# Two-layer trunk of gated attention and linear recurrence over 256 tokens

A Trainium2 kernel in Tile, and a series of changes to it. Each change is traced through the code, then its result is given.

The kernel runs 256 tokens of width 2048 through two layers and a final scaling, with the weights of `ws` streamed from DRAM in halves into the ring `raws`. `prepare` splits each half into a float32r high part on ScalarE and a low part on VectorE, and TensorE forms each product from high and low pieces. Chunks for which `_blockwise` holds go through `mm_s`, which makes seven block products from seven weight blocks; GpSimd forms four of those blocks as sums in `weight_sums`. Much of what follows a chunk's products runs as generators on `bg` and `side`, which `pump` and `beside` advance after each half and `require` steps until a key is set. Tile tracks data and slot dependencies, while `order` and `InTurn` add edges without semaphores that fix scheduling order.

## The inputs

The reference program's inputs, by name, type and shape:

~~~text
x: float32 [1, 256, 2048]
norm_g: float32 [2, 2048]
w_in: float32 [2, 2048, 12304]
i_bias: float32 [2, 8]
f_bias: float32 [2, 8]
qk_conv: float32 [2, 4, 2048]
head_norm_g: float32 [2, 2048]
lru_conv_w: float32 [2, 4, 2048]
lru_conv_b: float32 [2, 2048]
w_a: float32 [2, 8, 256, 256]
b_a: float32 [2, 2048]
w_x: float32 [2, 8, 256, 256]
b_x: float32 [2, 2048]
lam: float32 [2, 2048]
w_out: float32 [2, 4096, 2048]
final_g: float32 [2048]
~~~

## The kernel

This version passes the check below. Parts that the changes do not touch are left out, as marked.

~~~python
from collections import deque
from contextlib import ExitStack
import concourse.bass as bass
import concourse.tile as tile
from concourse import mybir
from concourse.masks import make_identity
from concourse._compat import with_exitstack
F32 = mybir.dt.float32
F32R = mybir.dt.float32r
AF = mybir.ActivationFunctionType
ALU = mybir.AluOpType
AX = mybir.AxisListType
PSUM = bass.MemoryType.PSUM
P = 128
D = 2048
T = 256
KT = D // P
DEPTH = 2
NH = 8
NG = 4
EPS = 1e-6
DK_SCALE = 128.0 ** -0.5
C_QK, C_V, C_O, C_Z, C_XB, C_ZB = 0, 2048, 4096, 6144, 8208, 10256
O_NG, O_HG, O_QKW, O_LW, O_LB, O_BA, O_BX, O_LAM, NPAR = 0, 16, 32, 96, 160, 176, 192, 208, 224
AHEAD = 3
SUMMED = 5
LANDING = 10.0
SENT, FETCHED, USED, ADDED = 2.5, 6.0, 4.0, 2.6
SETTLED = 4.0
FAR = 15.0
BORDER = 7
BLANKS = 7
RAW, SPLIT = 7296, 4608
FULL = 3.0
LAG = {"wH": 0, "wL": 1}
def _nunits(item):
    return {"in": 4, "out": 2, "gate": 1, "last": 8}[item[0]]
def _blockwise(item):
    return item[0] == "in" and item[2] in ("o", "v", "z") and (item[3] > 0 or item[2] == "z")
def _sequence():
    def halves(item):
        return [(item, j) for j in range(2 * _nunits(item))]
    def mixed(a, b):
        if not b:
            return a
        n, out = len(b) // len(a), []
        for i, h in enumerate(a):
            out += b[n * i : n * i + n] + [h]
        return out
# ... lines 50 to 70 left out
def _plan():
    return list(dict.fromkeys(item for item, _ in _sequence()))
def _blocks():
    at, n = {}, 0
    for item in _plan():
        for j in range(_nunits(item)):
            at[item, j] = n
            n += 1
    return at
def _by_channel(l, kind, g):
    return (l, kind, g) == (0, "zb", NG - 1)
@with_exitstack
def tile_trunk(ctx, tc, x, xt, par, gw, gb, ws, final_g, out):
    nc = tc.nc
    PE = nc.tensor
    done = {"wH": [], "wL": []}
    def order(ins, prev):
        tc.add_manual_dep(ins.ins, prev.ins.name,
                          mybir.DependencyInfo(mybir.DependencyClass.NoSync, mybir.DependencyReason.DATA),
                          reason="an order of the program")
    def paced(ins, prev):
        tc.add_manual_dep(ins.ins, prev.ins.name,
                          mybir.DependencyInfo(mybir.DependencyClass.Sync, mybir.DependencyReason.DATA),
                          reason="a transfer begun behind it")
    class Behind:
        def __init__(self, engine, key):
            self.engine, self.key = engine, key
        def __getattr__(self, name):
            f = getattr(self.engine, name)
            def g(*a, **k):
                ins = f(*a, **k)
                if st.get("behind"):
                    order(ins, done[self.key][-1 - LAG[self.key]])
                return ins
            return g
    class InTurn:
        def __init__(self, engine):
            self.engine = engine
        def __getattr__(self, name):
            f = getattr(self.engine, name)
            def g(*a, **k):
                ins = f(*a, **k)
                if "gq" in st:
                    order(ins, st["gq"])
                st["gq"] = ins
                return ins
            return g
    V, S, G = Behind(nc.vector, "wL"), Behind(nc.scalar, "wH"), InTurn(nc.gpsimd)
    const = ctx.enter_context(tc.tile_pool(name="const", bufs=1))
    raws = const.tile([P, RAW], F32, name="raws")
    highs, lows = (const.tile([P, SPLIT], F32R, name=n) for n in ("highs", "lows"))
    act = ctx.enter_context(tc.tile_pool(name="act", bufs=1))
    work = ctx.enter_context(tc.tile_pool(name="work", bufs=1))
    small = ctx.enter_context(tc.tile_pool(name="small", bufs=2))
    dram = ctx.enter_context(tc.tile_pool(name="dram", bufs=1, space=bass.MemoryType.DRAM))
    psum = ctx.enter_context(tc.tile_pool(name="psum", bufs=1, space=PSUM))
    st = {"lag": 0.0, "t": 0.0, "nprep": 0, "acc": 0, "aux": 0, "fr": False, "held": []}
    def aux(name):
        st["aux"] = 1 - st["aux"]
        return psum.tile([P, 512], F32, tag=f"aux{st['aux']}", name=name)
    def new_acc():
        st["acc"] = (st["acc"] + 1) % 3
        while st["acc"] in st["held"]:
            st["acc"] = (st["acc"] + 1) % 3
        return psum.tile([P, 2, 512], F32, tag=f"acc{st['acc']}", name="acc")
    blank = work.tile([P, T], F32, tag="blk", name="blank")
# ... lines 137 to 139 left out
    warm = const.tile([P, 1], F32, name="warm")
    S.copy(out=warm, in_=blank[:, 0:1])
    xd = [dram.tile([P, 2, 512], F32, name=f"x_d{c}") for c in range(4)]
    def new_x_acc():
        st["xa"] = [act.tile([P, 2, D // 2], F32, tag=f"xa{i}", name="x_acc") for i in range(2)]
    def xa(c, t=slice(0, 2), at=0, n=512):
        o = 512 * (c % 2) + at
        return st["xa"][c // 2][:, t, o : o + n]
    def load_x_acc():
        new_x_acc()
        for c in range(4):
            timed.append((st["n"] + 2 * c, lambda c=c: load_x_c(c)))
    def load_x_c(c):
        order(nc.sync.dma_start(out=xa(c), in_=xd[c]), st["ld"])
    def store_x(c):
        S.dma_start(out=xd[c], in_=xa(c))
# ... lines 156 to 159 left out
    pars = const.tile([P, DEPTH, NPAR], F32, name="pars")
    S.dma_start(out=pars[:, 0, 0:16], in_=par[:, 0:16])
    XTAGS = ("sA", "sC", "sD", "sE")
    def load_xt(c, b):
        if b == 0:
            xT_parts.append(work.tile([P, 4, T], F32, tag=XTAGS[c], name=f"xp{c}"))
        k = 4 * c + 2 * b
        nc.sync.dma_start(out=xT_parts[c][:, 2 * b : 2 * b + 2, :], in_=xtv[:, k : k + 2, :])
    def load_gw(l):
        gwr.append(work.tile([P, KT, 16], F32, tag="c4", name="gwr", bufs=2))
        nc.sync.dma_start(out=gwr[l], in_=gw[l])
# ... lines 171 to 179 left out
    def use_x(c):
        square_sum(c)
        store_x(c)
        if c == 3:
            st["x_in"] = True
    gbs = const.tile([NH, DEPTH, 2], F32, name="gbs")
    gwr = []
    ident = const.tile([P, P], F32, name="ident")
    make_identity(nc, ident)
    ones = const.tile([P, P], F32R, name="ones")
    G.memset(ones.bitcast(F32), 1.0)
    epst = const.tile([P, 1], F32, name="epst")
    G.memset(epst, EPS)
    def tt_(o, a, b, op):
        return V.tensor_tensor(out=o, in0=a, in1=b, op=op)
    def stt(o, a, s, b, op0, op1):
        return V.scalar_tensor_tensor(out=o, in0=a, scalar=s, in1=b, op0=op0, op1=op1)
    def ts_(o, a, s1, op0, s2=None, op1=None):
        if s2 is None:
            return V.tensor_scalar(out=o, in0=a, scalar1=s1, scalar2=None, op0=op0)
        return V.tensor_scalar(out=o, in0=a, scalar1=s1, scalar2=s2, op0=op0, op1=op1)
    def log1p_exp_half(x_, tl, behind=None):
        z = tl("z")
        i0 = stt(z, x_, -1.0, x_, ALU.mult, ALU.min)
        if behind is not None:
            order(i0, behind)
        S.activation(out=z, in_=z, func=AF.Exp)
        yield 0.25
# ... lines 208 to 225 left out
    sp4 = const.tile([P, DEPTH, 16], F32, name="sp4")
    sp8 = const.tile([P, DEPTH, 16], F32, name="sp8")
    lam = pars[:, :, O_LAM : O_LAM + 16]
    def lam_gen():
        lams = const.tile([P, 4, DEPTH, 16], F32, name="lams")
        def tl_lam(nm):
            return lams[:, "zdsn".index(nm)]
        ql = yield from log1p_exp_half(lam, tl_lam, st["split_end"])
        nl = tl_lam("n")
        ts_(nl, lam, -4.0, ALU.mult, 0.0, ALU.max)
        stt(sp4, ql, 8.0, nl, ALU.mult, ALU.add)
        ts_(sp8, sp4, -2.0, ALU.mult)
        yield 1.5
    bg = deque()
    timed = []
    def pump():
        i = 0
        while i < len(bg) and st["lag"] < FULL:
            try:
                c = next(bg[i])
            except StopIteration:
                del bg[i]
                continue
            if c is None:
                break
            if c == "wait":
                i += 1
            else:
                st["lag"] += c
    side = []
    def beside():
        for g in list(side):
            try:
                next(g)
            except StopIteration:
                side.remove(g)
    def before(t):
        return st["t"] < t and not st.get("forced")
    def pause(g, us, waits):
        t = st["t"] + us
        while before(t) if g < NG - 1 else waits > 0:
            waits -= 1
            yield "wait"
    def require(key):
        i = 0
        while key not in st:
            st["forced"] = True
            beside()
            i = step(i) if bg else 0
        st["forced"] = False
    def step(i):
        i %= len(bg)
        try:
            return i + 1 if next(bg[i]) == "wait" else 0
        except StopIteration:
            del bg[i]
            return 0
    def drain():
        i = 0
        st["forced"] = True
        while bg:
            i = step(i)
    halves = []
    seq, blocks = _sequence(), _blocks()
    def load_half(n, hf):
        lo, hi = hf["place"]
        raw = raws[:, lo : lo + 1024]
        (item, j), i = hf["at"], hf["i"]
        src = ws[blocks[item, j]]
        if n < 8:
            w = 512 if n < 2 else 1024
            load_xt(n // 2, i)
            for o in range(0, 1024, w):
                nc.sync.dma_start(out=raw[:, o : o + w], in_=src[:, 1024 * i + o : 1024 * i + o + w])
        elif hf["paired"] or hf["blocked"]:
            o, u = 1024 * (j % 2) + 512 * i, blocks[item, j // 2]
            st["ld"] = nc.sync.dma_start(out=raw.rearrange("p (s n) -> p s n", s=2),
                                         in_=ws[u : u + 3 : 2, :, o : o + 512].rearrange("s p n -> p s n"))
        else:
            st["ld"] = nc.sync.dma_start(out=raw, in_=src[:, 1024 * i : 1024 * i + 1024])
        if i == 1 and 3 <= n // 2 < 7:
            load_x(n // 2 - 3)
    def add_unit(mms, before=None, after=None, paired=False, own=None, blocked=False):
        halves.append([dict(i=i, mm=mms[i], split=None, paired=paired, own=own and own[i], blocked=blocked,
                            before=before if i == 0 else None, after=after if i == 1 else None) for i in range(2)])
    def weight_sums(hf):
        lo = hf["place"][0]
        b = raws[:, lo : lo + 1792].rearrange("p (b n) -> p b n", b=7)
        G.tensor_tensor(out=b[:, 4:6], in0=b[:, 0:4:3], in1=b[:, 1:2].to_broadcast([P, 2, 256]), op=ALU.add)
        G.tensor_tensor(out=b[:, 6], in0=b[:, 4], in1=b[:, 3], op=ALU.add)
        G.tensor_tensor(out=b[:, 1], in0=b[:, 6], in1=b[:, 2], op=ALU.add)
    def prepare(n, hf):
        if hf["i"] == 1 and 7 <= n < 15:
            use_x(n // 2 - 3)
        lo, hi = hf["place"]
        R = raws[:, lo:hi]
        if hf["own"]:
            H, L = hf["own"]()
        else:
            h0 = hf["hplace"][0]
            H, L = (t_[:, h0 : h0 + hi - lo] for t_ in (highs, lows))
        opening = n < 8
        chained = n > 8 and (hf["own"] or st.get("was own"))
        before_ = st.get("wH"), st.get("wL")
        for j, cs in enumerate((slice(0, 512), slice(512, 1024)) if opening else (slice(0, hi - lo),)):
            if opening:
                kt = 2 * n + j
                split_xT(0, kt // 4, xT_parts[n // 2][:, kt % 4 : kt % 4 + 1, :], (kt,), st.get("wH"))
            st["wH"] = S.copy(out=H[:, cs], in_=R[:, cs])
            st["wL"] = tt_(L[:, cs], R[:, cs], H.bitcast(F32)[:, cs], ALU.subtract)
        if chained:
            order(st["wH"], before_[0])
            order(st["wL"], before_[1])
        st["was own"] = hf["own"]
        hf["split"] = (H, L)
        st["lag"] += 2.0 if hf["blocked"] else 1.2
        for key in done:
            done[key].append(st[key])
    def mm_a(acc, aH, aL, k0, first, last, paired=False):
        def f(H, L):
            cols = "p (s k c) -> p k s c" if paired else "p (k c) -> p k c"
            Hv = H.rearrange(cols, k=2, **({"s": 2} if paired else {}))
            Lv = L.rearrange(cols, k=2, **({"s": 2} if paired else {}))
            a_H, a_L, ps = aH(), aL(), acc()
            for k in range(2):
# ... lines 351 to 358 left out
                for t, (a_, W, b, z) in turns:
                    o = ps[:, t, :].rearrange("p (s c) -> p s c", s=2) if paired else ps[:, t, :]
                    st["mm"] = PE.matmul(o, a_[:, kt, P * t : P * t + P], W[:, k], start=b, stop=z)
        return f
    def mm_s(l, box, kt):
        def x(r, c):
            return lambda: [st["x"][:, 8 * c + kt, a, P * r : P * r + P] for a in range(2)]
        def s(i):
            return lambda: [st["sums", l][i][:, a, kt] for a in range(2)]
        def f(H, L):
            if kt == 0:
                for k in "ab":
                    box[k] = new_acc()
                    st["held"].append(st["acc"])
            a, b = box["a"], box["b"]
            for A, w, bank, at in ((x(0, 0), 0, a[:, 0], 0), (x(0, 1), 2, a[:, 1], 0), (s(1), 6, a[:, 1], 1),
                                   (s(2), 5, b[:, 0], 0), (s(0), 4, b[:, 0], 1),
                                   (s(3), 3, b[:, 1], 0), (x(1, 1), 1, b[:, 1], 1)):
                o, cs = bank[:, 256 * at : 256 * at + 256], slice(256 * w, 256 * w + 256)
                aH, aL = A()
                PE.matmul(o, aH, H[:, cs], start=kt == 0 and at == 0, stop=False, skip_group_check=True)
                PE.matmul(o, aH, L[:, cs], start=False, stop=False, skip_group_check=True)
                st["mm"] = PE.matmul(o, aL, H[:, cs], start=False, stop=kt == 7, skip_group_check=True)
        return f
    def joined_blocks(box):
        st["held"].clear()
        a, b = box["a"], box["b"]
        res = work.tile([P, 2, 512], F32, tag="tok", name="res")
# ... lines 387 to 391 left out
        p1 = r[:, 3 * n : 4 * n]
        tt_(r[:, 0 : 2 * n].rearrange("p (s n) -> p s n", s=2), p2_p6, p1.unsqueeze(1).to_broadcast([P, 2, n]), ALU.add)
        tt_(r[:, 2 * n : 3 * n], r[:, n : 2 * n], p7, ALU.add)
        tt_(r[:, n : 2 * n], p5, r[:, n : 2 * n], ALU.subtract)
# ... lines 396 to 399 left out
    def mm_b(acc, k0, first, last):
# ... lines 401 to 412 left out
        return f
    def chunk_in(l, kind, g, postfn, beforefn=None):
        def make_acc():
            box = {}
            def acc():
                if "t" not in box:
                    box["t"] = new_acc()
                return box["t"]
            return acc
        paired = kind in ("qk", "xb", "zb")
        if _blockwise(("in", l, kind, g)):
            box = {}
            for u in range(4):
# ... lines 426 to 441 left out
    def bc(ap2, n):
        return ap2.unsqueeze(1).to_broadcast([P, n, T])
    def rms_stats(l):
        ss = st["ss"]
        ms = small.tile([P, 2], F32, tag="ms", name="ms")
        V.tensor_reduce(out=ms, in_=ss, axis=AX.X, op=ALU.add)
        rstd = small.tile([P, 2], F32, tag="rstd", name="rstd")
        S.activation(out=rstd, in_=ms, func=AF.Sqrt, bias=epst, scale=1.0 / D)
        V.reciprocal(out=rstd, in_=rstd)
        st["rstd", l] = rstd
        neg = small.tile([P, 2], F32, tag="neg", name="neg")
        ts_(neg, rstd, -1.0, ALU.mult)
        st["neg", l] = neg
    def rms_bcast(l):
        rstd = st["rstd", l]
        dg = work.tile([P, 2, 2, P], F32R, tag="sF", name="dg")
        for t in range(2):
            r_ = rstd[:, t : t + 1]
            order(ts_(dg[:, 0, t, :], ident, r_, ALU.mult), st["wL"])
            stt(dg[:, 1, t, :], ident, r_, dg.bitcast(F32)[:, 0, t, :], ALU.mult, ALU.subtract)
        yield None
        if l > 0:
            gates_mm(l)
        yield None
        ps = aux("ps_rb")
        for a in range(2):
            order(PE.matmul(ps[:, 0:T], ones, dg[:, a].rearrange("p t c -> p (t c)"), start=a == 0, stop=a == 1), st["mm"])
        yield None
        rb = small.tile([P, T], F32, tag="rb", name="rb", bufs=1)
        order(V.tensor_copy(out=rb, in_=ps[:, 0:T]), st["wL"])
        st["rb", l] = rb
    def new_ss():
        st["ss"] = small.tile([P, 2, 4], F32, tag="ss", name="ss", bufs=1)
    def square_sum(c):
        for t in range(2):
            junk = work.tile([P, 512], F32, tag="sF", name="junk")
            S.activation(out=junk, in_=xa(c, t), func=AF.Square,
                         accum_out=st["ss"][:, t, c : c + 1])
    def conv(x_, o, ct, wcol, l, bias):
        wv = pars[:, l, wcol : wcol + 4]
        if bias is None:
            S.activation(out=o[:, ct, :], in_=x_[:, ct, :], func=AF.Copy, scale=wv[:, 3:4])
        else:
            S.activation(out=o[:, ct, :], in_=x_[:, ct, :], func=AF.Identity, scale=wv[:, 3:4], bias=bias)
        for d in (1, 2, 3):
            stt(o[:, ct, d:T], x_[:, ct, 0 : T - d], wv[:, 3 - d : 4 - d], o[:, ct, d:T], ALU.mult, ALU.add)
    def new_tok():
        return work.tile([P, 4, 4, 2, 32], F32, tag="tok", name="tok")
    def by_block(tok, t):
        return tok[:, :, :, t, :].rearrange("p m c j -> p c m j")
    def to_channels(l, acc, back=G):
        require(("rstd", l))
        rstd = st["rstd", l]
        tok = new_tok()
        for t in range(2):
            S.activation(out=by_block(tok, t), in_=acc[:, t, :].rearrange("p (c m j) -> p c m j", c=4, m=4),
                         func=AF.Copy, scale=rstd[:, t : t + 1])
        return swapped(tok, back=back)
    def swapped(tok, blk=None, back=G):
# ... lines 501 to 503 left out
        if own_blk:
            blk = work.tile([P, 4, 256], F32, tag="blk", name="blk")
        st["lag"] += 1.2
        V.transpose(out=blk.rearrange("p m n -> p (m n)"), in_=tok.rearrange("p m c t j -> p (m c t j)"))
        moved = dram.tile([P, 4, 256], F32, tag="moved", name="moved", bufs=6)
        t0 = st["t"]
        sent = []
        def send():
            if not sent:
                sent.append(True)
                if st.get("send") is send:
                    del st["send"]
                for a in range(4):
                    nc.sync.dma_start(out=moved[:, a].rearrange("(m j) n -> j m n", m=4), in_=blk[32 * a : 32 * a + 32])
# ... lines 518 to 521 left out
        def landed(settle=USED):
# ... lines 523 to 528 left out
            fr = work.tile([P, 4, 4, 2, 32], F32, tag="fr", name="fr")
# ... lines 530 to 535 left out
    def taken():
        st["fr"] = False
    def pieces(fr):
        return fr.rearrange("p a c t i -> p (c t) a i")
    def whole(t_):
        return t_.rearrange("p c (t a i) -> p (c t) a i", t=2, a=4)
    def split_channels(fr, scale, H, L):
# ... lines 543 to 550 left out
    def joined(fr):
        ch = work.tile([P, 4, T], F32, tag="ch", name="ch")
        order(S.copy(out=whole(ch), in_=pieces(fr)), st["wH"])
        taken()
        return ch
    def evac_b(l, o, acc):
        require(("rb", l))
        nc.scalar.copy(out=o, in_=acc[:, :, 0:T])
        nc.vector.tensor_tensor(out=o, in0=o, in1=acc[:, :, T : 2 * T], op=ALU.add)
        nc.vector.tensor_tensor(out=o, in0=o, in1=bc(st["rb", l], 2), op=ALU.mult)
        st["lag"] += 1.2
    nG_d = [dram.tile([NH, T], F32, name=f"nG_d{l}") for l in range(DEPTH)]
    def gates(l):
        gr = gwr[l]
        st["gwp"] = []
        for i in range(2):
            gwp = act.tile([P, KT // 2, 104], F32R, tag=("yaH", "yaL")[i], name="gwp")
# ... lines 568 to 574 left out
    def gates_mm(l):
        ps = aux("ps_g")
        for kt in range(KT):
            gw_ = st["gwp"][kt // 8][:, kt % 8, :]
            m = PE.matmul(ps[0:104].rearrange("p (a t) -> p a t", a=2), gw_, st["x"][:, kt], start=kt == 0, stop=kt == KT - 1)
            if kt == 0:
                order(m, st["mm"])
        st["ps_g"] = ps
    def gates_gen(l):
        ps, rb = st["ps_g"], st["rb", l]
        scs = work.tile([P, 8, T], F32, tag="xcs", name="scs")
        def sc(nm):
            return scs[0:NH, "ifzsd".index(nm), :]
        def summed(o, t_, r):
            tt_(o, ps[r : r + 8, 0:T], rb[r : r + 8, :], ALU.mult)
            for q0, c0 in ((r, T), (64 + r, 0)):
                tt_(t_, ps[q0 : q0 + 8, c0 : c0 + T], rb[q0 : q0 + 8, :], ALU.mult)
                yield t_
# ... lines 593 to 603 left out
        Fc = sc("z")
        V.tensor_tensor_scan(out=Fc, data0=ones.bitcast(F32)[0:NH, 0:1].to_broadcast([NH, T]), data1=x_, initial=0.0, op0=ALU.mult, op1=ALU.add)
        sT = scs[0:64, 5, :]
        G.memset(sT, 0.0)
# ... lines 608 to 614 left out
        t0 = st["t"]
        while before(t0 + SENT):
            yield "wait"
        G.dma_start(out=nG_d[l], in_=nG)
# ... lines 619 to 623 left out
    def gates_tr(l):
        yield None
        yield None
        while ("nb", l, 0) not in st:
            yield "wait"
        sb = st["sb"]
        order(S.activation(out=sb[32:64], in_=sb[32:64], func=AF.Exp), st["wH"])
        sv = st["sb"].rearrange("p (t a i) -> p t a i", t=2, a=4)
        aT, em = at = [small.tile([P, 2, NH], F32, tag=f"at{q_}", name=f"at{q_}", bufs=1) for q_ in range(2)]
        for q_ in range(2):
            for a in range(4):
                cp = G.tensor_copy(out=at[q_][32 * a : 32 * a + 32], in_=sv[32 * q_ : 32 * q_ + 32, :, a, 0:NH])
                order(cp, st["nb", l, 0])
        st["aT", l], st["em", l] = aT, em
        yield 0.3
    def e_gen(l, g):
        while ("nG", l) not in st:
            yield "wait"
        while g > 0 and ("lru", l, g - 1) not in st:
            yield "wait"
        nb = work.tile([P, 2, T], F32, tag="sD", name="nb")
        src = nG_d[l][2 * g : 2 * g + 2, :].rearrange("h t -> (h t)").partition_broadcast(P)
        st["nb", l, g] = G.dma_start(out=nb.rearrange("p h t -> p (h t)"), in_=src)
        t0 = st["t"]
        while before(t0 + (LANDING if g > 0 else 1.6 * LANDING)) or ("aT", l) not in st:
            yield "wait"
        while (("ybT", l, g - 1) if g > 0 else ("sums made", l)) not in st:
            yield "wait"
        E = work.tile([P, 2, 384], F32, tag="sE", name="E")
        aT = st["aT", l]
# ... lines 654 to 657 left out
        yield 0.7
        order(S.activation(out=E, in_=E, func=AF.Exp), st["wH"])
        t0 = st["t"]
        while before(t0 + SENT):
            yield "wait"
        for h in range(2):
# ... lines 664 to 668 left out
    def mm3(o, aH, aL, bH, bL, first=True, last=True):
        PE.matmul(o, aH, bH, start=first, stop=False)
        PE.matmul(o, aH, bL, start=False, stop=False)
        PE.matmul(o, aL, bH, start=False, stop=last)
    def o_post(l, g, acc, sign="rstd"):
        if g > 0:
            require(("lru", l, g - 1))
        so = work.tile([P, 2, 512], F32, tag="sA", name="so")
        require(("rstd", l))
        rstd = st[sign, l]
        for t in range(2):
            S.activation(out=so[:, t, :], in_=acc[t], func=AF.Sigmoid, scale=rstd[:, t : t + 1])
        st["so", l, g] = so
    def v_post(l, g, acc):
        if g > 0:
            require(("lru", l, g - 1))
        vH = work.tile([P, 2, 2, 258], F32R, tag="sB", name="vH")
        vL = work.tile([P, 2, 2, 258], F32R, tag="sF", name="vL")
        require(("rstd", l))
        rstd = st["rstd", l]
        V.memset(vH.bitcast(F32)[:, :, :, 256:258], 1.0)
        V.memset(vL.bitcast(F32)[:, :, :, 256:258], 0.0)
        for t in range(2):
            av = acc[t].rearrange("p (h c) -> p h c", h=2)
            S.activation(out=vH[:, t, :, 0:256], in_=av, func=AF.Copy, scale=rstd[:, t : t + 1])
            stt(vL[:, t, :, 0:256], av, rstd[:, t : t + 1], vH.bitcast(F32)[:, t, :, 0:256], ALU.mult, ALU.subtract)
            st["lag"] += 0.75
        st["v", l, g] = (vH, vL)
    def qk_post(l, g, acc):
        bg.append(e_gen(l, g))
        landed = to_channels(l, acc)
        relaxed = 0 < g < NG - 1
        def gen():
            fr = yield from landed()
            while st.get("ch"):
                yield "wait"
            st["turning"] = st["ch"] = True
            ch = joined(fr)
            yield 0.3
            qc = work.tile([P, 4, T], F32, tag="c4", name="qc", bufs=2)
            sg = work.tile([P, 4, T], F32, tag="sC", name="qsg")
# ... lines 710 to 713 left out
            if relaxed:
                yield "wait"
            order(S.activation(out=sg, in_=qc, func=AF.Sigmoid), st["wH"])
            if relaxed:
                yield "wait"
            tt_(qc, qc, sg, ALU.mult)
            yield 1.2
            if relaxed:
                yield "wait"
            while ("aT", l) not in st:
                yield "wait"
            q = work.tile([P, 4, 2, T], F32R, tag="xcs", name="qks")
# ... lines 726 to 729 left out
            yield from pause(g, 7.0, 3)
            while any((k, l, g) not in st for k in ("E", "v", "so")) or st["ch"] or g < NG - 1 and before(st["ch_t"]):
                yield "wait"
            st["ch"] = True
            E, em, so, (vH, vL) = st["E", l, g], st["em", l], st["so", l, g], st["v", l, g]
            Pt = work.tile([P, 2, 384], F32, tag="ch", name="Pt")
# ... lines 736 to 752 left out
            PH = work.tile([P, 2, 384], F32R, tag="sD", name="PH")
            PL = work.tile([P, 2, 384], F32R, tag="sC", name="PL")
# ... lines 755 to 761 left out
            hh = work.tile([P, 2, 2, 256], F32, tag="sE", name="hh")
            mv = small.tile([P, 2, 2, 2], F32, tag="mv", name="mv", bufs=1)
            for h in range(2):
# ... lines 765 to 771 left out
                for t in range(2):
                    pn = pns[t]
                    dn = small.tile([P, 1], F32, tag="dn", name="dn")
# ... lines 775 to 778 left out
                    bs = small.tile([P, 6], F32, tag="bs", name="bs")
# ... lines 780 to 784 left out
            sd = small.tile([P, 2, 2], F32, tag="sd", name="sd", bufs=1)
# ... lines 786 to 794 left out
    def z_post(l, g, acc, sign="rstd"):
# ... lines 796 to 798 left out
        sz = work.tile([P, 2, 512], F32, tag="sC", name="sz")
        za = work.tile([P, 2, 512], F32, tag="sD", name="za")
# ... lines 801 to 804 left out
        yH = act.tile([P, 4, T], F32R, tag="yaH", name="yaH")
        yL = act.tile([P, 4, T], F32R, tag="yaL", name="yaL")
# ... lines 807 to 821 left out
    def xb_post(l, g, acc):
        landed = to_channels(l, acc)
        def gen():
# ... lines 825 to 830 left out
            xc = work.tile([P, 4, T], F32, tag="c4", name="xc", bufs=2)
# ... lines 832 to 838 left out
            xs = work.tile([P, 4, 2, T], F32R, tag="xcs", name="xcs")
# ... lines 840 to 846 left out
    def gate_half(l, g, which):
        def f(H, L):
# ... lines 849 to 851 left out
            o_t = work.tile([P, 4, T], F32, tag="sA" if which == 0 else "sB", name=f"gate{which}")
# ... lines 853 to 870 left out
    def gate_post(l, g):
        ending = g == NG - 1
        def gen():
# ... lines 874 to 877 left out
            Dt = work.tile([P, 4, T], F32, tag="sC", name="Dt")
# ... lines 879 to 889 left out
            a = work.tile([P, 4, T], F32, tag="sD", name="a")
# ... lines 891 to 912 left out
    def zb_post(l, g, acc):
        ending = (l, g) == (DEPTH - 1, NG - 1)
        landed = to_channels(l, acc, nc.sync if ending else G)
        def gen():
# ... lines 917 to 919 left out
            sg = work.tile([P, 4, T], F32, tag="sE", name="zsg")
# ... lines 921 to 928 left out
            zb = work.tile([P, 4, T], F32, tag="ch", name="zb")
            yH = act.tile([P, 4, T], F32R, tag="ybH", name="ybH")
            yL = act.tile([P, 4, T], F32R, tag="ybL", name="ybL")
# ... lines 932 to 942 left out
    def zb_post_c(l, g, acc, s_):
        if s_ == 0:
            require(("hz", l, g))
            st["zb", l, g] = work.tile([P, 4, T], F32, tag="sE", name="zb")
            yH = act.tile([P, 4, T], F32R, tag="ybH", name="ybH")
            yL = act.tile([P, 4, T], F32R, tag="ybL", name="ybL")
# ... lines 949 to 953 left out
        def gen():
            xc, _ = st["xc", l, g]
            sg = work.tile([P, 2, T], F32, tag="sF", name="zsg")
# ... lines 957 to 968 left out
    def split_xT(l, c, src, kts, behind=None):
        for j, kt in enumerate(kts):
            ng = pars[:, l, O_NG + kt : O_NG + kt + 1]
            xn = st["x_n"]
            i0 = S.activation(out=xn[:, kt, 0, :], in_=src[:, j, :], func=AF.Copy, scale=ng)
            if behind is not None:
                order(i0, behind)
            st["split_end"] = stt(xn[:, kt, 1, :], src[:, j, :], ng, xn.bitcast(F32)[:, kt, 0, :],
                                  ALU.mult, ALU.subtract)
    def new_xT():
        st["x_n"] = act.tile([P, KT, 2, T], F32R, tag="x", name="x_s")
    def gate_before(l, g):
        require(("xc", l, g))
        if g == NG - 1:
            load_x_acc()
    def out_chunk(l, g, c):
        box = {}
        def acc():
            if "t" not in box:
                box["t"] = new_acc()
            return box["t"]
        cs = slice(512 * c, 512 * c + 512)
        def postfn():
            ps = acc()
            if g < NG - 1:
                stage = work.tile([P, 2, 512], F32, tag="tok", name="stage")
# ... lines 995 to 1002 left out
            if c % 2:
                two = work.tile([P, 2, 1024], F32, tag="xcs", name="tokblk")
# ... lines 1005 to 1022 left out
            def split():
                fr = yield from landed(FETCHED)
                xn = st["x_n"][:, 4 * c : 4 * c + 4]
                split_channels(fr, pars[:, l + 1, O_NG + 4 * c : O_NG + 4 * c + 4], xn[:, :, 0, :], xn[:, :, 1, :])
                st["xT", l + 1, c] = True
                yield 1.2
            bg.appendleft(split())
        for half_src in range(2):
            key = ("ya", l, g) if half_src == 0 else ("yb", l, g)
            mms = [mm_a(acc, (lambda k=key: st[k][0]), (lambda k=key: st[k][1]), 2 * i,
                        half_src == 0 and i == 0, half_src == 1 and i == 1) for i in range(2)]
            ready = ("ybT" if half_src else "yT", l, g)
            add_unit(mms, before=lambda k=ready: require(k), after=postfn if half_src == 1 else None)
    def block_sums(l):
        sums = st["sums", l] = [act.tile([P, 2, 8, P], F32R, tag=f"xa{i}" if i < 2 else f"sums{i}", name="sums")
                                for i in range(4)]
        x_ = st["x"].bitcast(F32)
        def x(r, c):
            return lambda a: x_[:, 8 * c : 8 * c + 8, a, P * r : P * r + P]
        def s(i):
            return lambda a: sums[i].bitcast(F32)[:, a]
        for i, p, q, op in ((0, x(1, 0), x(1, 1), ALU.subtract), (1, s(0), x(0, 0), ALU.subtract),
                            (2, x(0, 0), x(1, 0), ALU.subtract), (3, x(0, 1), s(1), ALU.add)):
            t_ = work.tile([P, 8, P], F32, tag="sE", name="sum_t")
            for a, b, how in ((p(0), q(0), op), (t_, p(1), ALU.add), (t_, q(1), op)):
                G.tensor_tensor(out=t_, in0=a, in1=b, op=how)
                t0 = st["t"]
                while before(t0 + ADDED):
                    yield "wait"
            S.copy(out=sums[i][:, 0], in_=t_)
            tt_(sums[i][:, 1], t_, sums[i].bitcast(F32)[:, 0], ALU.subtract)
            yield 1.2
        st["sums made", l] = True
    def layer_start(l):
        def before(u):
            if l > 0:
                st["x"] = st["x_n"]
                require(("xT", l, u))
        return before
    def emit_in(l, kind, g):
        def first_gen(acc):
            gates(l)
            if l == 0:
                gates_mm(l)
            while "x_in" not in st:
                yield None
            rms_stats(l)
            o_post(l, g, (acc[:, 0, :], acc[:, 1, :]))
            side.append(block_sums(l))
            yield None
            yield None
            yield from rms_bcast(l)
            yield from gates_gen(l)
            yield from gates_tr(l)
            if l == 0:
                yield from lam_gen()
                st["sp"] = True
        posts = {"o": o_post, "v": v_post, "qk": qk_post, "xb": xb_post, "z": z_post,
                 "zb": zb_post_c if _by_channel(l, kind, g) else zb_post}
        if kind == "o" and g == 0:
            chunk_in(l, kind, g, lambda a: bg.append(first_gen(a)), layer_start(l))
        else:
            halved = kind in ("o", "v")
            chunk_in(l, kind, g, lambda a, *s_: posts[kind](l, g, (a[:, 0, :], a[:, 1, :]) if halved else a, *s_))
    def last_out(l, g):
        ov = out.rearrange("(tt p) c -> p tt c", p=P)
# ... lines 1089 to 1091 left out
        def load_fg():
            for i, tag in enumerate(("sA", "sC")):
                t_ = work.tile([P, 1024], F32, tag=tag, name=f"fg{i}")
                G.dma_start(out=t_, in_=final_g[1024 * i : 1024 * i + 1024].partition_broadcast(P))
                fg.append(t_)
        def acc(c, t):
            if (c, t) not in accs:
                if c < 3:
                    a = new_acc()
# ... lines 1101 to 1114 left out
        def mms(kp, c, t, H, L):
            products(acc(c, t), kp, t, H, L, slice(0, 512), kp == 0, kp == (1 if (c, t) == (3, 1) else 3))
        def add(c, t, ps, at=0):
            xs = xa(c, t, at, ps.shape[-1])
            tt_(xs, xs, ps, ALU.add)
            return xs
        def square(xs, t, slot):
            junk = work.tile([P, 512], F32, tag="sF", name="junk")
            S.activation(out=junk[:, 0 : xs.shape[-1]], in_=xs, func=AF.Square,
                         accum_out=st["ssf"][:, t, slot : slot + 1])
        def add_in(c, t):
            xs = add(c, t, acc(c, t))
            square(xs, t, c)
            if c < 3:
                G.tensor_tensor(out=xs, in0=xs, in1=fg[c // 2][:, 512 * (c % 2) : 512 * (c % 2) + 512], op=ALU.mult)
        def last_columns():
            for b in range(2):
                cs = slice(256 * b, 256 * b + 256)
                ps = new_acc()[:, 0, 0:256]
                for kp in (2, 3):
                    products(ps, kp, 1, *kept[kp][3], cs, kp == 2, kp == 3)
                square(add(3, 1, ps, 256 * b), 1, 3 + b)
        def finish(t):
            ms = small.tile([P, 1], F32, tag="ms", name="ms")
            V.tensor_reduce(out=ms, in_=st["ssf"][:, t, 0 : 4 + t], axis=AX.X, op=ALU.add)
            rs = small.tile([P, 1], F32, tag="rs", name="rs")
# ... lines 1141 to 1152 left out
        def half_fn(kp, c):
            def f(H, L):
                if kp == 0 and c == 0:
                    st["ssf"] = small.tile([P, 2, 5], F32, tag="ssf", name="ssf", bufs=1)
# ... lines 1157 to 1166 left out
                if c == 0:
                    early = small.tile([P, 1], F32, tag="early", name="early", bufs=1)
# ... lines 1169 to 1179 left out
        def own(c):
            def f():
                if c == 0:
                    st["own"] = act.tile([P, 4, 2, 2, 512], F32R, tag="x", name="w_own")
                return tuple(st["own"][:, c, i].rearrange("p s n -> p (s n)") for i in range(2))
            return f
# ... lines 1186 to 1205 left out
    def placed(key, size, within, sizes):
        at, held = 0, []
        for n, hf in enumerate(order_):
            w = sizes(hf)
            if not w:
                continue
            at = 0 if at + w > size else at
            hf[key] = (at, at + w)
            hf[within] = [m for m, lo, hi in held if lo < at + w and at < hi]
            held = [k for k in held if not (k[1] < at + w and at < k[2])] + [(n, at, at + w)]
            at += w
    placed("place", RAW, "free", lambda hf: 1792 if hf["blocked"] else 1024)
    placed("hplace", SPLIT, "hfree", lambda hf: 0 if hf["own"] else 1792 if hf["blocked"] else 1024)
    turn = [n for n, hf in enumerate(order_) if not hf["own"]]
    own_ = [n for n, hf in enumerate(order_) if hf["own"]]
    at = turn.index(own_[0] - 4) + 1
    for i, n in enumerate(own_):
        turn.insert(at + 2 * i, n)
    nload, nsum, nprep = 0, 0, 0
    for n, hf in enumerate(order_):
        st["n"] = n
        while nprep < len(turn):
            while nload < len(order_) and all(order_[k]["read"] for k in order_[nload]["free"]):
                load_half(nload, order_[nload])
                nload += 1
            while nsum < nload and nsum <= n + SUMMED:
                if order_[nsum]["blocked"]:
                    weight_sums(order_[nsum])
                nsum += 1
            m = turn[nprep]
            next_ = order_[m]
            if m >= nsum and not next_["own"]:
                break
            if not next_["own"] and (any(k >= n for k in next_["hfree"]) or sum(not h["own"] for h in order_[n:m]) > AHEAD):
                break
            st["behind"] = False
# ... lines 1242 to 1249 left out
        if hf["after"]:
            hf["after"]()
        while timed and timed[0][0] <= n:
            timed.pop(0)[1]()
        beside()
        pump()
        took = 2.46 if hf["blocked"] else 2.72
        st["lag"] = max(0.0, st["lag"] - took)
        st["t"] += took
    drain()
def _units():
    sl = lambda a, n: slice(a, a + n)
    units = []
    def chunk(l, kind, g):
        if kind in ("qk", "xb", "zb"):
            for s in range(2):
                if kind == "qk":
                    cs = [sl(256 * g + 128 * s, 128), sl(1024 + 256 * g + 128 * s, 128)]
                else:
                    cs = [sl((C_XB if kind == "xb" else C_ZB) + 512 * g + 256 * s, 256)]
                for u in range(2):
                    units.append([("w_in", l, (sl(1024 * u + 512 * i, 512), cs)) for i in range(2)])
        else:
            cs = [sl({"v": C_V, "o": C_O, "z": C_Z}[kind] + 512 * g, 512)]
            for u in range(4):
                units.append([("w_in", l, (sl(512 * u + 256 * i, 256), cs)) for i in range(2)])
    def out(l, g, c):
        for src in range(2):
            units.append([("w_out", l, (sl(2048 * src + 512 * g + 256 * i, 256), [sl(512 * c, 512)]))
                          for i in range(2)])
    for item in _plan():
        if item[0] == "in":
            chunk(*item[1:])
        elif item[0] == "gate":
            _, l, g = item
            units.append([(w, l, sl(2 * g, 2)) for w in ("w_a", "w_x")])
        elif item[0] == "out":
            out(*item[1:])
        else:
            _, l, g = item
            for kp in range(4):
                rows = sl(2048 * (kp // 2) + 512 * g + 256 * (kp % 2), 256)
                for c in (0, 2):
                    units.append([("w_out", l, (rows, [sl(512 * (c + i), 512)])) for i in range(2)])
    return units
def _layout(i):
    import numpy as np
    f = {k: np.asarray(v) for k, v in i.items()}
    def cols(a):
        return a.reshape(DEPTH, KT, P).transpose(2, 0, 1)
    def taps(a):
        return a.reshape(DEPTH, 4, KT, P).transpose(3, 0, 2, 1).reshape(P, DEPTH, KT * 4)
    par = np.concatenate([cols(f["norm_g"]), cols(f["head_norm_g"]), taps(f["qk_conv"]), taps(f["lru_conv_w"]),
                          cols(f["lru_conv_b"]), cols(f["b_a"]), cols(f["b_x"]), cols(f["lam"])], axis=2)
    x = f["x"].reshape(T, D)
    gw = f["w_in"][:, :, 8192:8208].reshape(DEPTH, KT, P, 16).transpose(0, 2, 1, 3)
    gb = np.stack([f["i_bias"], f["f_bias"]], axis=-1).transpose(1, 0, 2).reshape(NH, DEPTH * 2)
    units = _units()
    ws = np.empty((len(units), P, 2, 1024), np.float32)
    for n, u in enumerate(units):
        for i, (name, l, blocks) in enumerate(u):
            w = f[name][l]
            if name in ("w_a", "w_x"):
                piece = w[blocks].reshape(4, P, 256)
            else:
                rows, cols_ = blocks
                piece = np.concatenate([w[rows, c] for c in cols_], axis=1)
                piece = piece.reshape(-1, P, piece.shape[1])
            ws[n, :, i] = piece.transpose(1, 0, 2).reshape(P, 1024)
    return {"x": x, "xt": x.T, "par": par.reshape(P, DEPTH * NPAR), "gw": gw, "gb": gb,
            "ws": ws.reshape(len(units), P, 2048), "final_g": f["final_g"]}
def kernel(**inputs):
    import numpy as _np
# ... lines 1323 to 1328 left out
    for name, a in _layout(inputs).items():
        a = _np.ascontiguousarray(a)
        arrays[f"in_{name}_dram"] = a
        args.append(nc.dram_tensor(f"in_{name}_dram", a.shape, _mybir.dt.from_np(a.dtype), kind="ExternalInput").ap())
    args.append(nc.dram_tensor("out_0_dram", (T, D), _mybir.dt.from_np(_np.dtype("float32")), kind="ExternalOutput").ap())
# ... lines 1334 to 1338 left out
~~~

## The check

Each version is built for the chip and then run in the instruction-level simulator with its race detector on. The run must end, and the outputs must be finite and agree with the reference within bounds. A version can fail by a data race (a PSUM bank conflict among them), a semaphore race, a deadlock, NaN or inf, wrong values, a read of memory that it has not written, or a refusal by the build. The simulator fills memory that was never written with NaN and refuses most reads of bytes that still belong to an earlier tile. Tile gives a tile its slot at its first write; tiles of one tag take their slots in the order in which the code first writes them, while other ready work may be reordered; a deadlock over slots is found when the kernel is built.

## Change 1, to the kernel above

This one passes the check and is taken as given; some later changes start from it.

~~~diff
--- before.py
+++ after.py
@@ -236,7 +236,7 @@
         stt(sp4, ql, 8.0, nl, ALU.mult, ALU.add)
         ts_(sp8, sp4, -2.0, ALU.mult)
         yield 1.5
-    bg = deque()
+    bg, aside = deque(), []
     timed = []
     def pump():
         i = 0
@@ -252,13 +252,9 @@
                 i += 1
             else:
                 st["lag"] += c
-    side = []
-    def beside():
-        for g in list(side):
-            try:
-                next(g)
-            except StopIteration:
-                side.remove(g)
+    def beside(g):
+        aside.append(g)
+        bg.append(g)
     def before(t):
         return st["t"] < t and not st.get("forced")
     def pause(g, us, waits):
@@ -270,8 +266,7 @@
         i = 0
         while key not in st:
             st["forced"] = True
-            beside()
-            i = step(i) if bg else 0
+            i = step(i)
         st["forced"] = False
     def step(i):
         i %= len(bg)
@@ -297,7 +292,7 @@
             load_xt(n // 2, i)
             for o in range(0, 1024, w):
                 nc.sync.dma_start(out=raw[:, o : o + w], in_=src[:, 1024 * i + o : 1024 * i + o + w])
-        elif hf["paired"] or hf["blocked"]:
+        elif hf["paired"]:
             o, u = 1024 * (j % 2) + 512 * i, blocks[item, j // 2]
             st["ld"] = nc.sync.dma_start(out=raw.rearrange("p (s n) -> p s n", s=2),
                                          in_=ws[u : u + 3 : 2, :, o : o + 512].rearrange("s p n -> p s n"))
@@ -311,9 +306,9 @@
     def weight_sums(hf):
         lo = hf["place"][0]
         b = raws[:, lo : lo + 1792].rearrange("p (b n) -> p b n", b=7)
-        G.tensor_tensor(out=b[:, 4:6], in0=b[:, 0:4:3], in1=b[:, 1:2].to_broadcast([P, 2, 256]), op=ALU.add)
-        G.tensor_tensor(out=b[:, 6], in0=b[:, 4], in1=b[:, 3], op=ALU.add)
-        G.tensor_tensor(out=b[:, 1], in0=b[:, 6], in1=b[:, 2], op=ALU.add)
+        G.tensor_tensor(out=b[:, 4:6], in0=b[:, 1:3], in1=b[:, 0:1].to_broadcast([P, 2, 256]), op=ALU.add)
+        G.tensor_tensor(out=b[:, 6], in0=b[:, 4], in1=b[:, 2], op=ALU.add)
+        G.tensor_tensor(out=b[:, 0], in0=b[:, 6], in1=b[:, 3], op=ALU.add)
     def prepare(n, hf):
         if hf["i"] == 1 and 7 <= n < 15:
             use_x(n // 2 - 3)
@@ -371,9 +366,9 @@
                     box[k] = new_acc()
                     st["held"].append(st["acc"])
             a, b = box["a"], box["b"]
-            for A, w, bank, at in ((x(0, 0), 0, a[:, 0], 0), (x(0, 1), 2, a[:, 1], 0), (s(1), 6, a[:, 1], 1),
+            for A, w, bank, at in ((x(0, 0), 1, a[:, 0], 0), (x(0, 1), 3, a[:, 1], 0), (s(1), 6, a[:, 1], 1),
                                    (s(2), 5, b[:, 0], 0), (s(0), 4, b[:, 0], 1),
-                                   (s(3), 3, b[:, 1], 0), (x(1, 1), 1, b[:, 1], 1)):
+                                   (s(3), 2, b[:, 1], 0), (x(1, 1), 0, b[:, 1], 1)):
                 o, cs = bank[:, 256 * at : 256 * at + 256], slice(256 * w, 256 * w + 256)
                 aH, aL = A()
                 PE.matmul(o, aH, H[:, cs], start=kt == 0 and at == 0, stop=False, skip_group_check=True)
@@ -647,7 +642,7 @@
         t0 = st["t"]
         while before(t0 + (LANDING if g > 0 else 1.6 * LANDING)) or ("aT", l) not in st:
             yield "wait"
-        while (("ybT", l, g - 1) if g > 0 else ("sums made", l)) not in st:
+        while g > 0 and ("ybT", l, g - 1) not in st:
             yield "wait"
         E = work.tile([P, 2, 384], F32, tag="sE", name="E")
         aT = st["aT", l]
@@ -680,8 +675,7 @@
             S.activation(out=so[:, t, :], in_=acc[t], func=AF.Sigmoid, scale=rstd[:, t : t + 1])
         st["so", l, g] = so
     def v_post(l, g, acc):
-        if g > 0:
-            require(("lru", l, g - 1))
+        require(("lru", l, g - 1) if g > 0 else ("sums made", l))
         vH = work.tile([P, 2, 2, 258], F32R, tag="sB", name="vH")
         vL = work.tile([P, 2, 2, 258], F32R, tag="sF", name="vL")
         require(("rstd", l))
@@ -1043,7 +1037,7 @@
             return lambda a: sums[i].bitcast(F32)[:, a]
         for i, p, q, op in ((0, x(1, 0), x(1, 1), ALU.subtract), (1, s(0), x(0, 0), ALU.subtract),
                             (2, x(0, 0), x(1, 0), ALU.subtract), (3, x(0, 1), s(1), ALU.add)):
-            t_ = work.tile([P, 8, P], F32, tag="sE", name="sum_t")
+            t_ = work.tile([P, 8, P], F32, tag="sB", name="sum_t")
             for a, b, how in ((p(0), q(0), op), (t_, p(1), ALU.add), (t_, q(1), op)):
                 G.tensor_tensor(out=t_, in0=a, in1=b, op=how)
                 t0 = st["t"]
@@ -1068,7 +1062,6 @@
                 yield None
             rms_stats(l)
             o_post(l, g, (acc[:, 0, :], acc[:, 1, :]))
-            side.append(block_sums(l))
             yield None
             yield None
             yield from rms_bcast(l)
@@ -1077,6 +1070,7 @@
             if l == 0:
                 yield from lam_gen()
                 st["sp"] = True
+            beside(block_sums(l))
         posts = {"o": o_post, "v": v_post, "qk": qk_post, "xb": xb_post, "z": z_post,
                  "zb": zb_post_c if _by_channel(l, kind, g) else zb_post}
         if kind == "o" and g == 0:
@@ -1251,7 +1245,6 @@
             hf["after"]()
         while timed and timed[0][0] <= n:
             timed.pop(0)[1]()
-        beside()
         pump()
         took = 2.46 if hf["blocked"] else 2.72
         st["lag"] = max(0.0, st["lag"] - took)
@@ -1261,7 +1254,11 @@
     sl = lambda a, n: slice(a, a + n)
     units = []
     def chunk(l, kind, g):
-        if kind in ("qk", "xb", "zb"):
+        if _blockwise(("in", l, kind, g)):
+            at = {"v": C_V, "o": C_O, "z": C_Z}[kind] + 512 * g
+            for u in range(4):
+                units.append([("blocks", l, (256 * u + 128 * i, at)) for i in range(2)])
+        elif kind in ("qk", "xb", "zb"):
             for s in range(2):
                 if kind == "qk":
                     cs = [sl(256 * g + 128 * s, 128), sl(1024 + 256 * g + 128 * s, 128)]
@@ -1308,8 +1305,11 @@
     ws = np.empty((len(units), P, 2, 1024), np.float32)
     for n, u in enumerate(units):
         for i, (name, l, blocks) in enumerate(u):
-            w = f[name][l]
-            if name in ("w_a", "w_x"):
+            w = f["w_in" if name == "blocks" else name][l]
+            if name == "blocks":
+                r, c = blocks
+                piece = np.stack([w[r + a : r + a + P, c + b : c + b + 256] for a, b in ((0, 256), (0, 0), (1024, 256), (1024, 0))])
+            elif name in ("w_a", "w_x"):
                 piece = w[blocks].reshape(4, P, 256)
             else:
                 rows, cols_ = blocks
~~~

## Change 2, to the kernel above

~~~diff
--- before.py
+++ after.py
@@ -371,9 +371,9 @@
                     box[k] = new_acc()
                     st["held"].append(st["acc"])
             a, b = box["a"], box["b"]
-            for A, w, bank, at in ((x(0, 0), 0, a[:, 0], 0), (x(0, 1), 2, a[:, 1], 0), (s(1), 6, a[:, 1], 1),
+            for A, w, bank, at in ((x(0, 0), 1, a[:, 0], 0), (x(0, 1), 3, a[:, 1], 0), (s(1), 6, a[:, 1], 1),
                                    (s(2), 5, b[:, 0], 0), (s(0), 4, b[:, 0], 1),
-                                   (s(3), 3, b[:, 1], 0), (x(1, 1), 1, b[:, 1], 1)):
+                                   (s(3), 2, b[:, 1], 0), (x(1, 1), 0, b[:, 1], 1)):
                 o, cs = bank[:, 256 * at : 256 * at + 256], slice(256 * w, 256 * w + 256)
                 aH, aL = A()
                 PE.matmul(o, aH, H[:, cs], start=kt == 0 and at == 0, stop=False, skip_group_check=True)
~~~

The change renumbers four of the seven weight blocks that `mm_s` multiplies, leaving the load and the sums as they were. Two things are to be checked: whether each index `w` in `mm_s` names the block that `load_half` and `weight_sums` leave at that place in `raws`, and whether each product still pairs the operands that `joined_blocks` assumes when it combines the banks.

Write W(c, d) for channel half c and column half d. For a blocked half, `ws[u : u + 3 : 2, :, o : o + 512]` brings 512 columns from unit `u` and 512 from the unit 1024 channels further on. Places 0 to 3 of 256 columns in `raws` are therefore W(0,0), W(0,1), W(1,0), W(1,1). `weight_sums` puts W(0,0)+W(0,1) in 4, W(1,1)+W(0,1) in 5 and W(0,0)+W(0,1)+W(1,1) in 6. Its last line overwrites place 1 with the sum of all four blocks.

`mm_s` now has `(x(0, 0), 1, a[:, 0], 0)` and `(x(0, 1), 3, a[:, 1], 0)`. The first multiplies by the four-block sum and the second by W(1,1). Tokens 0 to 127 in the first 256 columns need x(0,0)·W(0,0) + x(0,1)·W(1,0), which `joined_blocks` forms by adding `p1` to `p2_p6`. Likewise `s(3)` now meets W(1,0) where it needs W(1,1), and `x(1, 1)` meets W(0,0) where it needs the four-block sum.

All seven places are written and in range, so nothing is refused: every blocked chunk gets finite but wrong numbers.

Verdict: it gives wrong values.

Result: the version gave wrong values.

~~~text
output 0 (1, 256, 2048): relative error 1.308e+00 (under 2e-2 is asked for); farthest at (0, 108, 250): 20.173664093017578 for -28.289796829223633
~~~

## Change 3, on top of change 1

~~~diff
--- before.py
+++ after.py
@@ -292,7 +292,7 @@
             load_xt(n // 2, i)
             for o in range(0, 1024, w):
                 nc.sync.dma_start(out=raw[:, o : o + w], in_=src[:, 1024 * i + o : 1024 * i + o + w])
-        elif hf["paired"]:
+        elif hf["paired"] or hf["blocked"]:
             o, u = 1024 * (j % 2) + 512 * i, blocks[item, j // 2]
             st["ld"] = nc.sync.dma_start(out=raw.rearrange("p (s n) -> p s n", s=2),
                                          in_=ws[u : u + 3 : 2, :, o : o + 512].rearrange("s p n -> p s n"))
@@ -306,9 +306,9 @@
     def weight_sums(hf):
         lo = hf["place"][0]
         b = raws[:, lo : lo + 1792].rearrange("p (b n) -> p b n", b=7)
-        G.tensor_tensor(out=b[:, 4:6], in0=b[:, 1:3], in1=b[:, 0:1].to_broadcast([P, 2, 256]), op=ALU.add)
-        G.tensor_tensor(out=b[:, 6], in0=b[:, 4], in1=b[:, 2], op=ALU.add)
-        G.tensor_tensor(out=b[:, 0], in0=b[:, 6], in1=b[:, 3], op=ALU.add)
+        G.tensor_tensor(out=b[:, 4:6], in0=b[:, 0:4:3], in1=b[:, 1:2].to_broadcast([P, 2, 256]), op=ALU.add)
+        G.tensor_tensor(out=b[:, 6], in0=b[:, 4], in1=b[:, 3], op=ALU.add)
+        G.tensor_tensor(out=b[:, 1], in0=b[:, 6], in1=b[:, 2], op=ALU.add)
     def prepare(n, hf):
         if hf["i"] == 1 and 7 <= n < 15:
             use_x(n // 2 - 3)
@@ -320,18 +320,12 @@
             h0 = hf["hplace"][0]
             H, L = (t_[:, h0 : h0 + hi - lo] for t_ in (highs, lows))
         opening = n < 8
-        chained = n > 8 and (hf["own"] or st.get("was own"))
-        before_ = st.get("wH"), st.get("wL")
         for j, cs in enumerate((slice(0, 512), slice(512, 1024)) if opening else (slice(0, hi - lo),)):
             if opening:
                 kt = 2 * n + j
                 split_xT(0, kt // 4, xT_parts[n // 2][:, kt % 4 : kt % 4 + 1, :], (kt,), st.get("wH"))
             st["wH"] = S.copy(out=H[:, cs], in_=R[:, cs])
             st["wL"] = tt_(L[:, cs], R[:, cs], H.bitcast(F32)[:, cs], ALU.subtract)
-        if chained:
-            order(st["wH"], before_[0])
-            order(st["wL"], before_[1])
-        st["was own"] = hf["own"]
         hf["split"] = (H, L)
         st["lag"] += 2.0 if hf["blocked"] else 1.2
         for key in done:
~~~

The change returns blocked halves to the strided two-unit load, restores the earlier block numbers in `weight_sums`, and drops the `chained` orders in `prepare`. Two things are to be checked: whether the strided read in `load_half` fetches the blocks that `_layout` stores in `ws` for a blocked unit, and whether the places where `weight_sums` reads and writes match the indices `w` in `mm_s`.

In the version it starts from, `_layout` stores half i of blocked unit v as four 256-column blocks of channel tile 2v+i: W(0,1), W(0,0), W(1,1), W(1,0), where W(c, d) is channel half c, column half d. The strided branch takes 512 columns at `o = 1024 * (j % 2) + 512 * i` from units `j // 2` and `j // 2 + 2`. For j=0, i=0 these are W(0,1) and W(0,0) of tile 0, then W(0,1) and W(0,0) of tile 4. That half is due tile 0's W(1,1) and W(1,0) in places 2 and 3; no block of channels 1024 and up arrives.

`weight_sums` now writes its four-block sum to place 1, while `mm_s` still has `(x(0, 0), 1, a[:, 0], 0)` and `(x(1, 1), 0, b[:, 1], 1)`. So x(0,0) would meet the sum where W(0,0) belongs, and x(1,1) a plain block, even with the right data. The load fault comes first, since the sums read what it left.

The dropped orders are `NoSync` edges and move no value. Every place is written, so the outputs are finite and wrong.

Verdict: it gives wrong values.

Result: the version gave wrong values.

~~~text
output 0 (1, 256, 2048): relative error 1.355e+00 (under 2e-2 is asked for); farthest at (0, 190, 613): 28.95123291015625 for -23.479326248168945
~~~

## Change 4, on top of change 1

~~~diff
--- before.py
+++ after.py
@@ -320,18 +320,12 @@
             h0 = hf["hplace"][0]
             H, L = (t_[:, h0 : h0 + hi - lo] for t_ in (highs, lows))
         opening = n < 8
-        chained = n > 8 and (hf["own"] or st.get("was own"))
-        before_ = st.get("wH"), st.get("wL")
         for j, cs in enumerate((slice(0, 512), slice(512, 1024)) if opening else (slice(0, hi - lo),)):
             if opening:
                 kt = 2 * n + j
                 split_xT(0, kt // 4, xT_parts[n // 2][:, kt % 4 : kt % 4 + 1, :], (kt,), st.get("wH"))
             st["wH"] = S.copy(out=H[:, cs], in_=R[:, cs])
             st["wL"] = tt_(L[:, cs], R[:, cs], H.bitcast(F32)[:, cs], ALU.subtract)
-        if chained:
-            order(st["wH"], before_[0])
-            order(st["wL"], before_[1])
-        st["was own"] = hf["own"]
         hf["split"] = (H, L)
         st["lag"] += 2.0 if hf["blocked"] else 1.2
         for key in done:
~~~

The change removes from `prepare` the `chained` orders that tied each split to the preceding one around halves with their own tile. Two things are to be checked: whether tracked dependencies alone keep each split's writes to `highs`, `lows` and `w_own` behind the earlier readers of those bytes, and whether `w_own` can still take the slot of tag `x` without a circular wait among reordered splits.

A half without its own tile writes the slices of `highs` and `lows` given by `hplace`. The loop stops before `prepare` while `any(k >= n for k in next_["hfree"])`, so every half that last held overlapping columns belongs to an earlier pass. The diff moves no read, so reads that stood before a split in the code still do, and Tile tracks the new `S.copy` and subtraction as writes after them. A half with its own tile writes `st["own"][:, c, i]`, tracked the same way. The deleted orders tied ScalarE copy to ScalarE copy and VectorE subtraction to subtraction; neither ever tied a write to a TensorE reader.

`w_own` has 4·2·2·512 = 8192 words per partition, as `x_s` has 16·2·256, and they share the single slot of tag `x`. `w_own` waits for the accessors of `x_s`, and the code order of first writes on that tag is untouched. `turn.insert(at + 2 * i, n)` alternates own and ordinary splits, and the deleted orders placed an ordinary split behind an own one. The diff adds no edge, tile or write, so any circle left would already stand in the version it starts from, which builds.

Verdict: it passes the check.

Result: the version passed the check.

## Change 5, to the kernel above

~~~diff
--- before.py
+++ after.py
@@ -325,18 +325,12 @@
             h0 = hf["hplace"][0]
             H, L = (t_[:, h0 : h0 + hi - lo] for t_ in (highs, lows))
         opening = n < 8
-        chained = n > 8 and (hf["own"] or st.get("was own"))
-        before_ = st.get("wH"), st.get("wL")
         for j, cs in enumerate((slice(0, 512), slice(512, 1024)) if opening else (slice(0, hi - lo),)):
             if opening:
                 kt = 2 * n + j
                 split_xT(0, kt // 4, xT_parts[n // 2][:, kt % 4 : kt % 4 + 1, :], (kt,), st.get("wH"))
             st["wH"] = S.copy(out=H[:, cs], in_=R[:, cs])
             st["wL"] = tt_(L[:, cs], R[:, cs], H.bitcast(F32)[:, cs], ALU.subtract)
-        if chained:
-            order(st["wH"], before_[0])
-            order(st["wL"], before_[1])
-        st["was own"] = hf["own"]
         hf["split"] = (H, L)
         st["lag"] += 2.0 if hf["blocked"] else 1.2
         for key in done:
~~~

The change deletes the explicit orders between consecutive splits in `prepare` where either half uses its own tile, together with their bookkeeping. Two things are to be checked: whether `w_own`, first written without those orders, still gets its slot of tag `x` after the last reader of `x_s`, and whether every matmul still reads a finished `H` and `L` when neighbouring splits are free to be reordered.

`own` creates `w_own` at `c == 0` on tag `x` of `act`, a pool with `bufs=1`; `new_xT` makes each `x_s` on that tag too. Tile releases `x_s` only after all its accessors, and the first `S.copy` into `w_own` needs that slot. The deleted calls linked one `S.copy` to the last and one subtraction to the last, through `NoSync` edges; no TensorE reader of `x_s` was at either end. The slot wait stands, and taking edges away cannot close a circle, since first writes on a tag keep their code order.

Within a half, `S.copy` writes `H`, `tt_` reads `H` and writes `L`, and `hf["split"] = (H, L)` follows both. Products such as `PE.matmul(o, aH, L[:, cs], ...)` read those same slices. The Trainium skill's architecture overview says engines synchronise only through semaphores; here Tile derives them from these tracked accesses. Neighbouring splits may swap because `placed` lists in `hfree` the halves still on record for the columns that an ordinary half takes, and the loop prepares that half only when all those numbers are below `n`; an own half writes `w_own` instead. Each product still finds its own finished pair.

Verdict: it passes the check.

Result: the version passed the check.
